# A change to a kernel

A Trainium2 kernel in Tile. Each change is traced through the code before it is run; then its result is given, and at the end why.

## The inputs

From the reference program:

~~~python
D_MODEL = 1024
BATCH = 1
SEQ = 1024
DEPTH = 2
DEC_BATCH = 8
DEC_SEQ = 8
PAST_LEN = 8192
PAGE_SIZE = 128
N_MIXERS = 2
N_CONV_LAYERS = (DEPTH + 1) // 2
N_SSM_LAYERS = DEPTH // 2
CONV_WIDTH = 31
GROUP_SIZE = 16
N_GROUPS = D_MODEL // GROUP_SIZE
STATE_DIM = 64
D_FF = int(math.ceil(8 * D_MODEL / 3 / 256)) * 256
EPS = 1e-6
DT_MIN = 1e-3
DT_MAX = 1e-1
kernel_name = "hybrid_conformer_conv_s5_decoder_step"
~~~

The reference program's inputs, by name, type and shape:

~~~text
x_prompt: float32 [1, 1024, 1024]
x_sample: float32 [8, 8, 1024]
cache_conv: float32 [1, 8, 30, 1024]
state_ssm_re: float32 [1, 8, 64, 64]
state_ssm_im: float32 [1, 8, 64, 64]
norm_mix: float32 [2, 1024]
norm_ffn: float32 [2, 1024]
norm_final: float32 [1024]
conv_w_pw1: float32 [1, 1024, 2048]
conv_b_pw1: float32 [1, 2048]
conv_w_dw: float32 [1, 31, 1024]
conv_b_dw: float32 [1, 1024]
conv_ln_g: float32 [1, 1024]
conv_ln_b: float32 [1, 1024]
conv_w_pw2: float32 [1, 1024, 1024]
ssm_lam_re: float32 [1, 64, 64]
ssm_lam_im: float32 [1, 64, 64]
ssm_log_dt: float32 [1, 64]
ssm_b_re: float32 [1, 64, 64, 16]
ssm_b_im: float32 [1, 64, 64, 16]
ssm_c_re: float32 [1, 64, 16, 64]
ssm_c_im: float32 [1, 64, 16, 64]
ssm_d: float32 [1, 1024]
ssm_w_glu: float32 [1, 1024, 2048]
ssm_b_glu: float32 [1, 2048]
ffn_w_gate: float32 [2, 1024, 2816]
ffn_w_up: float32 [2, 1024, 2816]
ffn_w_down: float32 [2, 2816, 1024]
~~~

## The kernel

This version passes the check below. Parts that the changes do not touch are left out, as marked.

~~~python
import math
from contextlib import ExitStack, contextmanager
import concourse.bass as bass
import concourse.tile as tile
from concourse import mybir
from concourse._compat import with_exitstack
F32 = mybir.dt.float32
F32R = mybir.dt.float32r
I32 = mybir.dt.int32
AF = mybir.ActivationFunctionType
ALU = mybir.AluOpType
P = 128
D = 1024
NFB = D // P
SEQ = 1024
NB, NS = 8, 8
L = 8
NCK = SEQ // L
NCOL = NB + NCK
NT = L * NCOL
DFF = 2816
NFF = DFF // P
W = 31
HIST = W - 1
WIN = HIST + NS
NM = 5
PADC = NM - 1
YLAG = 2
LAG = 2
G, C, PS = 64, 16, 64
GF = P // C
GU = GF // 2
NU = G // GU
TU = (0, 2)
NLV = 7
EPS = 1e-6
TB = 68
CH = ((0, 408), (408, 408), (816, 272))
HT, QT = NT // 2, NT // 4
NPR, NKP = NFF // 2, NFB // 2
K_GM0, K_GF0, K_GM1, K_GF1, K_GFIN = 0, 8, 16, 24, 32
K_B1V, K_B1G, K_BDW, K_LNG, K_LNB, K_BGV, K_BGG = 40, 48, 56, 64, 72, 80, 88
K_TAP = 96
K_DREP = K_TAP + NFB * W
K_GREP = K_DREP + G
K_MC = K_GREP + G
K_MJ = K_MC + C
K_SIG = K_MJ + L
K_KR, K_KI = K_SIG + 1, K_SIG + 2
K_ID = K_SIG + 4
K_RJ = K_ID + P
NK = K_RJ + P + L
@with_exitstack
def decoder_kernel(ctx: ExitStack, tc: tile.TileContext, A):
    nc = tc.nc
    V, S, PE, GP, SP = nc.vector, nc.scalar, nc.tensor, nc.gpsimd, nc.sync
    cpool = ctx.enter_context(tc.tile_pool(name="cpool", bufs=1))
    spool = ctx.enter_context(tc.tile_pool(name="spool", bufs=2))
    wpool = ctx.enter_context(tc.tile_pool(name="wpool", bufs=3))
    bpool = ctx.enter_context(tc.tile_pool(name="bpool", bufs=32))
    psum = ctx.enter_context(tc.tile_pool(name="psum", bufs=6, space=bass.MemoryType.PSUM))
    paux = ctx.enter_context(tc.tile_pool(name="paux", bufs=2, space=bass.MemoryType.PSUM))
    dram = ctx.enter_context(tc.tile_pool(name="dram", bufs=1, space=bass.MemoryType.DRAM))
    cst = cpool.tile([P, NK], F32, name="cst")
    ident = cst[:, K_ID : K_ID + P]
    ones = cpool.tile([P, P], F32, name="ones")
    GP.memset(ones, 1.0)
    def big(name, dt=F32):
        return bpool.tile([P, NT], dt, tag="big", name=name)
    def claim(t):
        GP.memset(t[:, :1], 0.0)
    @contextmanager
    def later(n):
        at = tc.cur_priority
        tc.cur_priority = at + n
        yield
        tc.cur_priority = at
    def col(k, i=0):
        return cst[:, k + i : k + i + 1]
    def mm_bank(name):
        return psum.tile([P, 512], F32, tag="mm", name=name)
    def aux_bank(name):
        return paux.tile([P, 512], F32, tag="aux", name=name)
    def banks(name):
        return [mm_bank(f"{name}_{i}") for i in range(3)]
    def fetch_weight(src, name):
        w = wpool.tile([P, D], F32, tag="w", name=name, bufs=3)
        SP.dma_start(w, src)
        return w, name
    def split_weight(w, name):
        wh = wpool.tile([P, D], F32R, tag="wg", name=f"{name}h", bufs=6)
        S.activation(wh, w, AF.Copy)
        wl = wpool.tile([P, D], F32R, tag="wg", name=f"{name}l", bufs=6)
        V.tensor_sub(wl, w, wh.bitcast(F32))
        return wh, wl
    def load_weight(src, name):
        return split_weight(*fetch_weight(src, name))
    def product(ps, w, wcols, x, first, last, chunks=range(len(CH))):
        wh, wl = w[0][:, wcols], w[1][:, wcols]
        for i, (a, b) in enumerate(((wh, x[0]), (wh, x[1]), (wl, x[0]))):
            for c in chunks:
                o, n = CH[c]
                PE.matmul(ps[c][:, :n], a, b[:, o : o + n], start=first and i == 0, stop=last and i == 2)
    def kcols(k):
        return slice(k * P, (k + 1) * P)
    def split_scaled(x, gain, name):
        h = big(f"{name}h", F32R)
        S.activation(h, x, AF.Copy, scale=gain)
        lo = big(f"{name}l", F32R)
        V.scalar_tensor_tensor(lo, x, gain, h.bitcast(F32), op0=ALU.mult, op1=ALU.subtract)
        return h, lo
    def split(x, name):
        h = big(f"{name}h", F32R)
        S.activation(h, x, AF.Copy)
        lo = big(f"{name}l", F32R)
        V.tensor_sub(lo, x, h.bitcast(F32))
        return h, lo
    def feature_sum(accs, o, n, scale, add, name):
        nb = n // TB
        ps = aux_bank(f"{name}ps")
        for c in range(nb):
            b = o + c * TB
            for i, acc in enumerate(accs):
                PE.matmul(
                    ps[:TB, c : c + 1], acc[:, b : b + TB], ones[:, 0:1], start=i == 0, stop=i == len(accs) - 1
                )
        s = spool.tile([TB, nb], F32, tag="st", name=f"{name}s", bufs=8)
        V.tensor_scalar(s, ps[:TB, :nb], scale, add, op0=ALU.mult, op1=ALU.add)
        return s
    def inv_sqrt(s, name, E=V, between=lambda: None):
        sh = list(s.shape)
        q, t = [spool.tile(sh, F32, tag="st", name=f"{name}{i}", bufs=8) for i in "qt"]
        V.tensor_scalar(q.bitcast(I32), s.bitcast(I32), -0.5, float(0x5F3759DF), op0=ALU.mult, op1=ALU.add)
        for _ in range(3):
# ... lines 135 to 144 left out
        return q
    def diagonal(q, o, n, name, place=big, E=V):
        dg = place(f"{name}dg")
        nb = n // TB
        E.tensor_mul(
            dg[:TB, :n].rearrange("p (c t) -> p c t", t=TB),
            ident[:TB, :TB].unsqueeze(1).to_broadcast([TB, nb, TB]),
            q[:, :nb].unsqueeze(2).to_broadcast([TB, nb, TB]),
        )
        return dg
    def spread(q, out, o, n, name, place=big, at=0):
        dg = diagonal(q, o, n, name, place)
        for i, (co, cn) in enumerate(CH):
            if o <= co < o + n:
                ps = aux_bank(f"{name}p{i}")
                PE.matmul(ps[:, :cn], ones[:TB], dg[:TB, co - o : co - o + cn], start=True, stop=True)
                S.activation(out[:, co - at : co - at + cn], ps[:, :cn], AF.Copy)
    def spread_steps(q, ps, o, n, name, E):
        dg = diagonal(q, o, n, name, E=E)
        for j in range(o // NCOL, (o + n) // NCOL):
            PE.matmul(
                ps[:, :NCOL],
                cst[:TB, K_RJ + L - j : K_RJ + L - j + P],
                dg[:TB, j * NCOL - o : (j + 1) * NCOL - o],
                start=o == HT and j == o // NCOL,
                stop=o == QT and j == (o + n) // NCOL - 1,
            )
    class SquareSum:
        def __init__(self, name, piece=big, pool=lambda fb, o: False):
            self.name, self.piece, self.pool, self.k = name, piece, pool, 0
            self.acc, self.begun = None, set()
        def add(self, x, fb, o=0, n=NT):
            c = slice(o, o + n)
            E = GP if self.pool(fb, o) else V
            if self.acc is None:
                self.acc = big(f"{self.name}acc")
            acc = self.acc[:, c]
            if o not in self.begun:
                self.begun.add(o)
                S.activation(acc, x[:, c], AF.Square)
            else:
                self.k += 1
                t = self.piece(f"{self.name}sq{self.k}")
                S.activation(t[:, :n], x[:, c], AF.Square)
                E.tensor_add(acc, acc, t[:, :n])
        def inv(self, o, n, E=V):
            nm = f"{self.name}_{o}"
            return inv_sqrt(feature_sum([self.acc], o, n, 1.0 / D, EPS, nm), nm, E)
# ... lines 193 to 195 left out
    for fb in range(NFB):
# ... lines 197 to 202 left out
    for fb in range(NFB):
# ... lines 204 to 206 left out
    ss = SquareSum("r0")
    for fb in range(NFB):
        ss.add(xt[fb], fb)
    q = ss.inv(0, NT)
    rs = big("rs")
    spread(q, rs, 0, NT, "rs")
    prev = cpool.tile([TB, NT // TB], F32, name="prev")
    V.tensor_copy(prev, q)
    ssm = {}
    def ssm_parameters():
# ... lines 217 to 222 left out
        def small(keep=False, w=1):
            if keep:
                n[0] += 1
                return cpool.tile(cp, F32, name=f"sk{n[0]}")
            place = next(p for p in scratch if p[1] + w <= NT // G)
            t, o = place
            place[1] = o + w
            return t[:, o * G : (o + w) * G]
# ... lines 231 to 257 left out
        V.tensor_scalar(q, q, magic, None, op0=ALU.subtract)
# ... lines 259 to 272 left out
        V.tensor_scalar(fh, fh, 768.0, None, op0=ALU.subtract)
# ... lines 274 to 276 left out
        zc = cpool.tile([P, NLV, G], F32, name="zc")
        zs = cpool.tile([P, NLV, G], F32, name="zs")
# ... lines 279 to 282 left out
        V.tensor_scalar(tq, tr, magic, None, op0=ALU.add)
        V.tensor_scalar(tq, tq, magic, None, op0=ALU.subtract)
# ... lines 285 to 288 left out
        V.tensor_scalar(tq, tr, magic, None, op0=ALU.add)
        V.tensor_scalar(tq, tq, magic, None, op0=ALU.subtract)
# ... lines 291 to 307 left out
        V.tensor_scalar(zsf, zsf, col(K_SIG), None, op0=ALU.mult)
# ... lines 309 to 312 left out
        V.tensor_scalar(nr, ar, 1.0, None, op0=ALU.subtract)
# ... lines 314 to 325 left out
        V.tensor_scalar(t1, cfi, col(K_KI), None, op0=ALU.mult)
        V.scalar_tensor_tensor(kcr, cfr, col(K_KR), t1, op0=ALU.mult, op1=ALU.add)
        V.tensor_scalar(t1, cfr, col(K_KI), None, op0=ALU.mult)
        V.scalar_tensor_tensor(kci, cfi, col(K_KR), t1, op0=ALU.mult, op1=ALU.subtract)
        def cmul(outr, outi, xr, xi):
            V.tensor_mul(t1, xr, ar)
            V.tensor_mul(t2, xi, ai)
            V.tensor_sub(outr, t1, t2)
            V.tensor_mul(t1, xr, ai)
            V.tensor_mul(t2, xi, ar)
            V.tensor_add(outi, t1, t2)
        Ar = cpool.tile([P, G, L + 1], F32, name="Ar")
        Ai = cpool.tile([P, G, L + 1], F32, name="Ai")
# ... lines 339 to 352 left out
        ed = dram.tile([2, C, L, G, P], F32, name="edup")
        ssm.update(Ar=Ar, Ai=Ai, m8=m8, zc=zc, zs=zs, kcr=kcr, kci=kci, p8=p8, q8=q8, e=e, et=et, ed=ed)
        for nm in ("v1", "w1", "tt", "tc", "ts"):
            ssm[nm] = [dram.tile([P, D], F32, name=f"st_{nm}{fb}") for fb in range(NFB)]
    def transpose_powers():
        e, et = ssm["e"], ssm["et"]
        for b in range(2):
            ps = aux_bank(f"et{b}")
            for j in range(4):
                jj = b * 4 + j
                PE.transpose(ps[:, j * P : (j + 1) * P], e[:, jj * P : (jj + 1) * P], ident)
            S.activation(et[:, b * 512 : (b + 1) * 512], ps, AF.Copy)
    def replicate_powers(c0, n):
        et, ed = ssm["et"], ssm["ed"]
        for c in range(c0, c0 + n):
            for r in range(2):
                S.dma_start(
                    ed[r, c].rearrange("j g h -> g j h"),
                    et[r * G : (r + 1) * G, : L * P].rearrange("g (j h) -> g j h", h=P),
                )
    def ssm_tables(pool, u):
        fb, half = u // 2, u % 2
# ... lines 375 to 377 left out
        def buf():
            n[0] += 1
            if pool is None:
                return big(f"b{u}_{n[0]}")[:, :576]
            return pool.tile([P, 576], F32, tag="b", name=f"b{u}_{n[0]}", bufs=5)
        def keep(t, kind):
            SP.dma_start(ssm[kind][fb][:, half * 512 : (half + 1) * 512], t[:, :512])
# ... lines 385 to 389 left out
        bw = bv[:, :512].rearrange("p (r g q) -> p r g q", r=2, q=PS)
        yield
        sb = [P, 2, GU, PS]
        V.tensor_mul(bw, bw, cst[:, K_GREP + g0 : K_GREP + g0 + GU].unsqueeze(1).unsqueeze(3).to_broadcast(sb))
# ... lines 394 to 402 left out
        else:
            bc = pool.tile([P, 5, GU, C], F32, tag="bc", name=f"bc{u}", bufs=1)
            xb = pool.tile([P, 3, GU, C], F32, tag="xb", name=f"xb{u}", bufs=1)
# ... lines 406 to 421 left out
        V.tensor_mul(x0, x0, bc[:, 4])
        xr = buf()
        S.activation(
            xr[:, :512].rearrange("p (g c j) -> p g c j", c=C, j=L),
            x0.unsqueeze(3).to_broadcast([P, GU, C, L]),
            AF.Copy,
        )
        yield
        ps = aux_bank(f"kr{u}")
        for g in range(GU):
            PE.matmul(ps[:, g * P : (g + 1) * P], xr[:, g * P : (g + 1) * P], wev[:, g, :, :L], start=True, stop=True)
        V.tensor_mul(
            dd,
# ... lines 435 to 442 left out
        V.tensor_scalar(tv, kv, col(K_MJ, 0), None, op0=ALU.mult)
# ... lines 444 to 448 left out
    def rotations(fb):
        gs = slice(fb * GF, (fb + 1) * GF)
        tcos, tsin, t1 = [big(f"rot{fb}_{i}") for i in range(3)]
        cv, sv, tmp = [t[:, :D].rearrange("p (g n) -> p g n", n=NCK) for t in (tcos, tsin, t1)]
        GP.tensor_copy(cv[:, :, 0], ssm["zc"][:, 0, gs])
        GP.tensor_copy(sv[:, :, 0], ssm["zs"][:, 0, gs])
        for lv in range(NLV):
            k = 1 << lv
# ... lines 457 to 461 left out
            ta = tmp[:, :, :k]
            GP.tensor_mul(c1, c0, ck)
            GP.tensor_mul(ta, s0, sk)
            GP.tensor_sub(c1, c1, ta)
            GP.tensor_mul(s1, s0, ck)
            GP.tensor_mul(ta, c0, sk)
            GP.tensor_add(s1, s1, ta)
        SP.dma_start(ssm["tc"][fb], tcos[:, :D])
        SP.dma_start(ssm["ts"][fb], tsin[:, :D])
    ASUM = {
# ... lines 472 to 479 left out
    BSUM = {
# ... lines 481 to 488 left out
    def operand(out, n, spec, get, E, temp):
        x = get(spec[0])
        if len(spec) > 1:
            t = temp()
            (E.tensor_add if spec[2] > 0 else E.tensor_sub)(t, x, get(spec[1]))
            x = t
        S.activation(out[:, :n], x, AF.Copy)
        V.tensor_sub(out[:, n : 2 * n], x, out[:, :n].bitcast(F32))
    def halfprod(ps, a, ac, an, b, first, last, subs=(0, 1), at=0):
        for i, (ah, bh) in enumerate(((0, 0), (0, 1), (1, 0))):
            for s in subs:
                bo = bh * HT + s * QT
                mm = PE.matmul(
                    ps[s - at][:, :QT],
                    a[:, ah * an + ac : ah * an + ac + P],
                    b[:, bo : bo + QT],
                    start=first and i == 0,
                    stop=last and i == 2,
                )
        return mm
    xd = [[dram.tile([P, NT], F32, name=f"xd{i}_{fb}") for fb in range(NFB)] for i in range(2)]
    td = [[dram.tile([P, 2, NT], F32, name=f"td{i}_{q}") for q in range(NPR)] for i in range(2)]
    class Mixed:
        def __init__(self, layer, gain, name, scale, pool):
            self.layer, self.gain, self.name, self.scale, self.pool = layer, gain, name, scale, pool
            self.k, self.xs, self.b, self.ratio = 0, [], {}, None
            self.ss = SquareSum(name, self.temp, lambda fb, o: fb < NFB - 2)
        def temp(self, nm=""):
            self.k += 1
            return self.pool.tile([P, HT], F32, tag="tmp", name=f"{self.name}t{self.k}", bufs=2)
        def feed(self, fb):
            x = xt[fb]
            SP.dma_start(xd[self.layer][fb], x)
            t = x if fb < NFB - 2 else big(f"{self.name}xs{fb}")
            squares = lambda: [self.ss.add(x, fb, o, HT) for o in (0, HT)]
            if t is x:
                squares()
            V.scalar_tensor_tensor(t, x, col(self.gain, fb), self.scale, op0=ALU.mult, op1=ALU.mult)
            self.xs.append(t)
            if fb % 2 and fb < NFB - 1:
                self.combine(4, fb // 2)
            if t is not x:
                squares()
        def combine(self, i, p):
            def get(w):
                return self.xs[2 * p + int(w[0]) - 1][:, (int(w[1]) - 1) * HT : int(w[1]) * HT]
            self.b[i, p] = big(f"{self.name}b{i}_{p}", F32R)
            operand(self.b[i, p], HT, BSUM[i], get, V if p == NKP - 1 or p % 2 and i != 4 else GP, self.temp)
        def some(self, i):
            for p in range(NKP):
                if (i, p) not in self.b:
                    self.combine(i, p)
        def before(self, i):
            if i == 4:
                self.some(4)
                self.some(2)
        def after(self, i, last):
            if i == 4:
                self.some(3)
                self.sums_after = last
            elif i == 2:
                with tc.issue_after(self.sums_after.ins):
                    q = self.ss.inv(0, NT)
                t = spool.tile([TB, NT // TB], F32, tag="st", name=f"{self.name}ratio", bufs=8)
                V.reciprocal(t, prev)
                V.tensor_mul(q, q, t)
                self.ratio = big(f"{self.name}r")
                with tc.issue_after(last.ins):
                    spread(q, self.ratio, 0, NT, f"{self.name}r")
                self.some(5)
# ... lines 559 to 561 left out
    def ffn_up(layer, name, mixed, tp, extra=None):
# ... lines 563 to 572 left out
        def seven(kind, q, c, done, first=False):
            raw = {}
            nm = f"{name}{kind}{q}"
            for k, h in enumerate((("11", "22"), ("21", "12"))):
                w = wpool.tile([P, D], F32, tag="w", name=f"{nm}_{k}", bufs=3)
                SP.dma_start(w, A[kind][layer, q, :, k * D : (k + 1) * D])
                for i, b in enumerate(h):
                    raw[b] = w[:, i * 512 : (i + 1) * 512]
            for i, share in shares.items():
                g = wpool.tile([P, D], F32R, tag="wg", name=f"{nm}a{i}", bufs=6)
                operand(g, 512, ASUM[i], raw.get, GP, lambda: tp.tile([P, 512], F32, tag="ws", name=f"{nm}s{i}", bufs=2))
                ps = [mm_bank(f"{nm}m{i}_{s}") for s in range(2)]
                if first:
                    mixed.before(i)
                for p in range(NKP):
                    mm = halfprod(ps, g, p * P, 512, comb[i, p], p == 0, p == NKP - 1)
                if first:
                    mixed.after(i, mm)
                for w, sign, begin, last in share:
                    for s in range(2):
                        t, m = c[w][:, s * QT : (s + 1) * QT], ps[s][:, :QT]
                        if begin:
                            S.activation(t, m, AF.Copy, scale=float(sign))
                        else:
                            (V.tensor_add if sign > 0 else V.tensor_sub)(t, t, m)
                    if last:
                        done(w)
        for q in range(NPR):
            t0, t1 = big(f"{name}t{q}_0"), big(f"{name}t{q}_1")
            c = {"11": t0[:, :HT], "12": t0[:, HT:], "21": t1[:, :HT], "22": t1[:, HT:]}
            def gated(w):
                o = (int(w[1]) - 1) * HT
                r = mixed.ratio[:, o : o + HT]
                GP.tensor_mul(c[w], c[w], r)
                S.activation(c[w], c[w], AF.Silu)
                GP.tensor_mul(c[w], c[w], r)
            seven("gate", q, c, gated, q == 0)
            if extra is not None:
                extra(2 * q)
            t = big(f"{name}u{q}")
            u = {"21": t[:, :HT], "12": t[:, HT:]}
            u.update({w: mixed.temp() for w in ("11", "22")})
            def product(w):
                (V if w[0] == "1" else GP).tensor_mul(c[w], c[w], u[w])
            seven("up", q, u, product)
            SP.dma_start(td[layer][q][:, 0], t0)
# ... lines 619 to 621 left out
    def ffn_down(layer, name, on_chunk, on_block, before_last, tp):
        order = (2, 4, 6, 1, 3, 5, 7)
        into = {
            4: (("21", 1), ("11", 1)),
            2: (("21", 1), ("22", -1)),
            6: (("22", 1),),
            1: (("11", 1), ("22", 1)),
            3: (("12", 1), ("22", 1)),
            5: (("12", 1), ("11", -1)),
            7: (("11", 1),),
        }
        NJ = NFB // 2
        kept = {}
        def raw(side, w, p, i):
            pp = p // 2
            key = (side, w, pp, i if side == "b" and w in ("12", "21") else 0)
            n = 512 if side == "a" else HT
            if key not in kept:
                t = kept[key] = big(f"{name}{side}{w}_{pp}_{i}")
                m = min(2, NPR - 2 * pp)
                if side == "a":
                    k = ("11", "22", "21", "12").index(w)
                    SP.dma_start(
                        t[:, : m * n].rearrange("p (t c) -> p t c", t=m),
                        A["down"][layer, k, 2 * pp : 2 * pp + m].rearrange("t p c -> p t c"),
                    )
                else:
                    for e in range(m):
                        par, o = int(w[0]) - 1, (int(w[1]) - 1) * HT
                        SP.dma_start(t[:, e * n : (e + 1) * n], td[layer][2 * pp + e][:, par, o : o + HT])
            return kept[key][:, (p % 2) * n : (p % 2 + 1) * n]
        def operands(i, p, ahead=False):
            if ahead and p >= 6:
                ga = big(f"{name}da{i}_{p}", F32R)
            else:
                ga = wpool.tile([P, D], F32R, tag="wg", name=f"{name}da{i}_{p}", bufs=6)
            if ahead and p >= 3:
                gb = big(f"{name}db{i}_{p}", F32R)
            else:
                gb = tp.tile([P, NT], F32R, tag="bg", name=f"{name}db{i}_{p}", bufs=3)
            nm = f"{name}d{i}_{p}"
            operand(
                ga, 512, ASUM[i], lambda w: raw("a", w, p, i), GP,
                lambda: tp.tile([P, 512], F32, tag="ws", name=f"{nm}s", bufs=2),
            )
            operand(
                gb, HT, BSUM[i], lambda w: raw("b", w, p, i), V,
                lambda: tp.tile([P, HT], F32, tag="bs", name=f"{nm}t", bufs=2),
            )
            return ga, gb
        def quarter(j, w):
            o = (int(w[1]) - 1) * HT
            return xr[2 * j + int(w[0]) - 1][:, o : o + HT]
        def collect(i, j, bank, s):
            for w, sign in into[i]:
                c = quarter(j, w)[:, s * QT : (s + 1) * QT]
                (V.tensor_add if sign > 0 else V.tensor_sub)(c, c, bank[:, :QT])
        def piece(nm):
            return tp.tile([P, HT], F32, tag="bs", name=nm, bufs=2)
        ss = SquareSum(f"{name}n", piece)
        def done(j, w, o=None, n=HT):
            fb = 2 * j + int(w[0]) - 1
            o = (int(w[1]) - 1) * HT if o is None else o
            if on_block is not None:
                on_block(fb, o, n)
            return fb, o
        xr = []
        for i in order[:-1]:
            ps = []
            for j in range(NJ):
                bank = mm_bank if j < 3 else aux_bank
                ps.append([bank(f"{name}d{i}_{j}_{s}") for s in range(2)])
            groups = [(0, 1)] + [(p,) for p in range(2, NPR - 2)] + [(NPR - 2, NPR - 1)]
            for g in groups:
                ops = [operands(i, p) for p in g]
                for j in range(NJ):
                    for p, (ga, gb) in zip(g, ops):
                        halfprod(ps[j], ga, j * P, 512, gb, p == 0, p == NPR - 1)
            if not xr:
                for fb in range(NFB):
                    xr.append(big(f"{name}xr{fb}"))
                    SP.dma_start(xr[fb], xd[layer][fb])
                xt[:] = xr
            for j in range(NJ):
                for s in range(2):
                    collect(i, j, ps[j][s], s)
                if i == 4:
                    done(j, "21")
                if i == 3:
                    fb, o = done(j, "22")
                    ss.add(xr[fb], fb, o, HT)
                if i == 5:
                    fb, o = done(j, "12")
                    ss.add(xr[fb], fb, o, HT)
        for j in range(NJ):
            for s in range(2):
                ss.add(xr[2 * j + 1], 2 * j + 1, s * QT, QT)
        if before_last is not None:
            before_last()
        i = order[-1]
        after = iter(())
        ops = []
        def chunk(o):
            nonlocal after
            before, after = after, on_chunk(ss, o, QT)
            for _ in before:
                pass
        chunk(HT)
        chunk(HT + QT)
        for s in range(2):
            bank = [mm_bank(f"{name}d{i}_{j}_{s}") for j in range(NJ)]
            if s == 0:
                for p in range(NPR):
                    ops.append(operands(i, p, True))
                    for j in range(NJ):
                        halfprod([bank[j]], ops[p][0], j * P, 512, ops[p][1], p == 0, p == NPR - 1, (s,), s)
                    next(after, None)
            for j in range(NJ):
                if s == 1:
                    for p in range(NPR):
                        halfprod([bank[j]], ops[p][0], j * P, 512, ops[p][1], p == 0, p == NPR - 1, (s,), s)
                    next(after, None)
                collect(i, j, bank[j], s)
                fb, o = done(j, "11", s * QT, QT)
                ss.add(xr[fb], fb, o, QT)
            chunk(s * QT)
        for _ in after:
            pass
    yt = []
    with tc.tile_pool(name="conv", bufs=2) as cv:
        def pointwise(fb):
            if fb == 0:
                wv, wg = first_w
            else:
                wv = load_weight(A["pw1"][fb], f"pv{fb}")
                wg = load_weight(A["pw1"][NFB + fb], f"pg{fb}")
            pv, pg = banks(f"pv{fb}"), banks(f"pg{fb}")
            if fb == 0:
                for k in range(NFB):
                    product(pv, wv, kcols(k), xn[k], k == 0, k == NFB - 1)
                    product(pg, wg, kcols(k), xn[k], k == 0, k == NFB - 1)
            else:
                for p, w in ((pv, wv), (pg, wg)):
                    for k in range(NFB):
                        product(p, w, kcols(k), xn[k], k == 0, k == NFB - 1)
            v, sg = big(f"v{fb}"), big(f"sg{fb}")
            for p, (o, n) in zip(pv, CH):
                V.tensor_mul(v[:, o : o + n], p[:, :n], rs[:, o : o + n])
            for p, (o, n) in zip(pg, CH):
                V.tensor_mul(sg[:, o : o + n], p[:, :n], rs[:, o : o + n])
            S.activation(sg, sg, AF.Sigmoid, bias=col(K_B1G, fb))
            V.scalar_tensor_tensor(v, v, col(K_B1V, fb), sg, op0=ALU.add, op1=ALU.mult)
            return v
        def toeplitz(wr, fb, q):
            shp = [P, 2 * NM, C, L]
            t = cv.tile(shp, F32, tag="tz", name=f"tz{fb}_{q}", bufs=3)
            (V if fb >= NFB - 2 and q % 2 else GP).tensor_mul(
                t,
                wr[:, q * 2 * NM : (q + 1) * 2 * NM].unsqueeze(2).to_broadcast(shp),
                cst[:, K_MC : K_MC + C].unsqueeze(1).unsqueeze(3).to_broadcast(shp),
            )
            return t
        def relayout(fb, v):
            f0 = slice(fb * P, (fb + 1) * P)
            vj = v.rearrange("p (j n) -> p j n", n=NCOL)
            vs = dram.tile([P, L, NCK], F32, name=f"vs{fb}")
            SP.dma_start(vs, vj[:, :, NB:])
            u = big(f"u{fb}")
            uv = u[:, : GF * (PADC + NCK)].rearrange("p (g n) -> p g n", g=GF)
            GP.memset(uv[:, :, :PADC], 0.0)
            SP.dma_start(uv[:, :, PADC:], vs.rearrange("(g c) j n -> (c j) g n", g=GF))
            tail = cv.tile([P, L, 4], F32, tag="tail", name=f"tail{fb}")
            V.tensor_copy(tail, vj[:, :, NCOL - 4 :])
            SP.dma_start(A["vtail"][f0], tail)
            win = cv.tile([P, NB, WIN], F32, tag="win", name=f"win{fb}")
# ... lines 797 to 806 left out
            wr = cv.tile([P, GF * NM, L], F32, tag="wr", name=f"wr{fb}")
            SP.dma_start(wr, A["wrep"][fb])
            return uv, wr, y
        def depthwise(fb, uv, wr, y):
            yu = big(f"yu{fb}")
            yuv = yu[:, : GF * NCK].rearrange("p (g n) -> p g n", g=GF)
            ys = dram.tile([P, L, NCK], F32, name=f"ys{fb}")
# ... lines 814 to 853 left out
        def deviations(fb):
            V.scalar_tensor_tensor(yt[fb], yt[fb], col(K_BDW, fb), ln["c"], op0=ALU.add, op1=ALU.subtract)
            if fb == 0:
                S.activation(ln["q"], yt[fb], AF.Square)
            else:
                t = big(f"lnd{fb}")
                S.activation(t, yt[fb], AF.Square)
                V.tensor_add(ln["q"], ln["q"], t)
        staged, ln = [], {}
        silu = spool.tile([P, 1], F32, tag="silu", name="silu", bufs=1)
        GP.memset(silu, 0.0)
        for fb in range(NFB + LAG):
            if fb == 1:
                with later(400):
                    ssm_parameters()
            if 2 <= fb < 4:
# ... lines 870 to 872 left out
            if fb < NFB:
                staged.append(relayout(fb, pointwise(fb)))
            if 2 <= fb < NFB:
                rotations(fb - 2)
            if fb >= LAG:
                k = fb - LAG
                evac = depthwise(k, *staged[k])
                yt.append(staged[k][2])
                if k > 0:
                    with tc.issue_after(evac.ins):
                        moments(k - 1)
    with tc.tile_pool(name="lnp", bufs=2) as lp:
        def chunk_tile(tag, name, bufs=2):
            return lp.tile([P, CH[0][1]], F32, tag=tag, name=name, bufs=bufs)
# ... lines 887 to 896 left out
        def sums(o, n):
            nb = n // TB
            ps = aux_bank(f"ln{o}")
            for i, x in enumerate((ln["s"], ln["q"])):
                for k in range(nb):
                    at = i * nb + k
                    b = o + k * TB
                    mm = PE.matmul(ps[:TB, at : at + 1], x[:, b : b + TB], ones[:, 0:1], start=True, stop=True)
                    if o > 0 or i + k > 0:
                        tc.keep_in_program_order(mm)
            var, sm = [lp.tile([TB, nb], F32, tag="ls", name=f"ls{o}_{i}", bufs=6) for i in range(2)]
            V.tensor_scalar(sm, ps[:TB, :nb], 1.0 / D, None, op0=ALU.mult)
            V.tensor_scalar(var, ps[:TB, nb : 2 * nb], 1.0 / D, EPS, op0=ALU.mult, op1=ALU.add)
            return var, sm
        def scales(o, n, var, sm, between):
            sq = lp.tile(list(sm.shape), F32, tag="lm", name=f"lm{o}", bufs=2)
            V.tensor_mul(sq, sm, sm)
            V.tensor_sub(var, var, sq)
            between()
            q = inv_sqrt(var, f"lv{o}", between=between)
            V.tensor_mul(sm, sm, q)
            out = []
            for nm, t in (("r", q), ("m", sm)):
                out.append(chunk_tile(f"ln{nm}", f"ln{nm}{o}", 2))
                spread(t, out[-1], o, n, f"l{nm}{o}", lambda x: chunk_tile("dg", x), o)
            return out
        yn = [(big(f"n{fb}h", F32R), big(f"n{fb}l", F32R)) for fb in range(NFB)]
        def apply(o, n, lr, lm):
            c = slice(o, o + n)
            def low(fb):
                h, lo = yn[fb]
                V.tensor_sub(lo[:, c], yt[fb][:, c], h[:, c].bitcast(F32))
            last = [None, None]
            for fb in range(NFB):
                y = yt[fb][:, c]
                if fb > 1:
                    with tc.issue_after(last[fb % 2].ins):
                        V.tensor_mul(y, y, lr[:, :n])
                else:
                    V.tensor_mul(y, y, lr[:, :n])
                last[fb % 2] = V.tensor_sub(y, y, lm[:, :n])
                S.activation(y, y, AF.Silu, bias=col(K_LNB, fb), scale=col(K_LNG, fb))
                S.activation(yn[fb][0][:, c], y, AF.Copy)
                if fb > 0:
                    low(fb - 1)
                yield
            low(NFB - 1)
        work = iter(())
        stats = [sums(o, n) for o, n in CH]
        for (o, n), st in zip(CH, stats):
            pair = scales(o, n, *st, lambda: next(work, None))
            for _ in work:
                pass
            work = apply(o, n, *pair)
        for _ in work:
            pass
    xt = []
    with ExitStack() as st:
        mix, tp, tab = [st.enter_context(tc.tile_pool(name=nm, bufs=2)) for nm in ("mix0", "up0", "tab")]
        ahead = 3
        p2w = [load_weight(A["pw2"][fb], f"pw2_{fb}") for fb in range(ahead)]
        p2p = [[None] * len(CH) for _ in range(ahead)]
        for ci in range(len(CH)):
            for fb in range(ahead):
                p2p[fb][ci] = mm_bank(f"p2_{fb}_{ci}")
            for k in range(NFB):
                for fb in range(ahead):
                    product(p2p[fb], p2w[fb], kcols(k), yn[k], k == 0, k == NFB - 1, (ci,))
            if ci == 0:
                for fb in range(NFB):
                    xt.append(big(f"xr{fb}"))
                    SP.dma_start(xt[fb], A["xT"][fb * P : (fb + 1) * P])
            for fb in range(ahead):
                o, n = CH[ci]
                V.tensor_add(xt[fb][:, o : o + n], xt[fb][:, o : o + n], p2p[fb][ci][:, :n])
        scale0 = big("scale0")
        spread(prev, scale0, 0, NT, "scale0")
        mixed = Mixed(0, K_GF0, "f0", scale0, mix)
        for fb in range(ahead):
            mixed.feed(fb)
        for fb in range(ahead, NFB):
            t = xt[fb]
            w = load_weight(A["pw2"][fb], f"pw2_{fb}")
# ... lines 980 to 984 left out
            mixed.feed(fb)
            if fb < ahead + 2:
                rotations(NFB - 2 + fb - ahead)
            if fb == ahead:
                for u in range(TU[0], TU[1]):
                    with later(1000):
                        for _ in ssm_tables(tab, u):
                            pass
        def tables(f):
            if f < NU - TU[1]:
                for _ in ssm_tables(tab, f + TU[1]):
                    pass
        ffn_up(0, "f0", mixed, tp, tables)
    stash = {}
    def load_stash(fb):
        stash[fb] = {}
        for nm in ("v1", "w1", "tt", "tc", "ts"):
            if fb >= 3 and nm in ("tc", "ts"):
                t = wpool.tile([P, D], F32, tag="wg", name=f"ld_{nm}{fb}", bufs=6)
            else:
                t = big(f"ld_{nm}{fb}")
            SP.dma_start(t[:, :D], ssm[nm][fb])
            stash[fb][nm] = t
    hs = [dram.tile([P, L, NCOL], F32, name=f"hs{fb}") for fb in range(NFB)]
    rsu = cpool.tile([P, NCOL], F32, name="rsu")
    step_ps = []
    def store_x(fb, o, n):
        js = slice(o // NCOL, (o + n) // NCOL)
        SP.dma_start(hs[fb][:, js], xt[fb][:, o : o + n].rearrange("p (j n) -> p j n", n=NCOL))
    def step_scales(ss, o, n):
        E = V if o == QT else GP
        q = ss.inv(o, n, E)
        V.tensor_copy(prev[:, o // TB : (o + n) // TB], q)
        yield
        yield
        if not step_ps:
            step_ps.append(aux_bank("steps"))
        spread_steps(q, step_ps[0], o, n, f"steps{o}", E)
    with tc.tile_pool(name="down0", bufs=2) as tp:
        ffn_down(0, "f0", step_scales, store_x, lambda: load_stash(0), tp)
    yn = []
    su = {}
    def load_u(fb):
        su[fb] = big(f"su{fb}").rearrange("p (g n) -> p g n", g=GF)
        return SP.dma_start(su[fb], hs[fb].rearrange("(g c) j n -> (c j) g n", g=GF))
    with tc.tile_pool(name="ssm", bufs=6) as sm:
        s0 = sm.tile([P, G, NB], F32, tag="s0", name="s0", bufs=1)
        pend = sm.tile([P, G, NB], F32, tag="pend", name="pend", bufs=1)
        fc = sm.tile([P, G], F32, tag="fc", name="fc", bufs=1)
        fs = sm.tile([P, G], F32, tag="fs", name="fs", bufs=1)
        def swapped(fb):
            if fb == 0:
                for h in range(2):
                    x = su[fb][:, h * GU : (h + 1) * GU]
                    V.tensor_mul(x, x, step_ps[0][:, :NCOL].unsqueeze(1).to_broadcast([P, GU, NCOL]))
                V.tensor_copy(rsu, step_ps[0][:, :NCOL])
            else:
                GP.tensor_mul(su[fb], su[fb], rsu.unsqueeze(1).to_broadcast([P, GF, NCOL]))
            st = stash[fb]
            v1 = st["v1"][:, :D].rearrange("p (g h q) -> p g h q", h=2, q=PS)
            v1s = big(f"v1s{fb}")
            v1x = v1s[:, :D].rearrange("p (g h q) -> p g h q", h=2, q=PS)
# ... lines 1047 to 1053 left out
        def state_inputs(fb, hf):
            st, uv = stash[fb], su[fb]
            pst = aux_bank(f"pq{fb}_{hf}")
            p1 = [mm_bank(f"p1_{fb}_{hf}_{pr}") for pr in range(2)]
            halves[fb, hf] = p1, pst
            for k in range(GU):
                gl = hf * GU + k
                p1v = p1[k // 2][:, : 2 * NCOL].rearrange("p (g n) -> p g n", g=2)
                PE.matmul(
                    p1v[:, k % 2], st["v1v"][:, gl].rearrange("p h q -> p (h q)"), uv[:, gl], start=True, stop=True
                )
                PE.matmul(
                    pst[:, k * NCK : (k + 1) * NCK],
                    st["v1x"][:, gl].rearrange("p h q -> p (h q)"),
                    uv[:, gl, NB:],
                    start=True,
                    stop=True,
                )
        def states(fb, hf):
# ... lines 1073 to 1079 left out
            rot, rt, cw = [sm.tile([P, 576], F32, tag="r", name=f"r{fb}_{hf}_{i}") for i in range(3)]
# ... lines 1081 to 1108 left out
            halves[fb, hf] = cwv, swv
        def outputs(fb, hf, yu):
            st, uv = stash[fb], su[fb]
            cwv, swv = halves.pop((fb, hf))
            for pr in range(2):
                py = (mm_bank if pr == 0 else aux_bank)(f"py{fb}_{hf}_{pr}")
                pyv = py[:, : 2 * NCOL].rearrange("p (g n) -> p g n", g=2)
                for i in range(2):
                    k = pr * 2 + i
                    gl = hf * GU + k
                    gc = slice(gl * P, (gl + 1) * P)
                    PE.matmul(pyv[:, i], st["tt"][:, gc], uv[:, gl], start=True, stop=False)
                    PE.matmul(pyv[:, i], st["w1"][:, gc], cwv[:, k, :NCOL], start=False, stop=False)
                    PE.matmul(pyv[:, i], st["w1s"][:, gc], swv[:, k, :NCOL], start=False, stop=True)
                gl = hf * GU + pr * 2
                S.activation(yu[:, gl * NCOL : (gl + 2) * NCOL], py[:, : 2 * NCOL], AF.Gelu_apprx_tanh)
        gs = [dram.tile([P, L, NCOL], F32, name=f"gs{fb}") for fb in range(NFB)]
        def store_y(fb, yu):
            S.dma_start(gs[fb].rearrange("(g c) i n -> (c i) g n", g=GF), yu.rearrange("p (g n) -> p g n", g=GF))
        def load_y(fb):
            y = big(f"sy{fb}")
            SP.dma_start(y.rearrange("p (j n) -> p j n", j=L), gs[fb])
            return y
        def halved(fb, y):
            h, lo = big(f"g{fb}h", F32R), big(f"g{fb}l", F32R)
            S.activation(h, y, AF.Copy)
            GP.tensor_sub(lo, y, h.bitcast(F32))
            return h, lo
        first = load_u(0)
        swapped(0)
        with tc.issue_after(first.ins):
            load_stash(1)
            load_u(1)
# ... lines 1142 to 1147 left out
        for fb in range(NFB):
# ... lines 1149 to 1154 left out
            for hf in range(2):
# ... lines 1156 to 1158 left out
                elif fb + 1 < NFB:
                    state_inputs(fb + 1, 0)
                outputs(fb, hf, yu)
            store_y(fb, yu)
            if fb + 2 < NFB:
                swapped(fb + 2)
            if fb > 0:
                yn.append(halved(fb - 1, y))
            if fb >= YLAG:
                product(pg0, wg0, kcols(fb - YLAG), yn[fb - YLAG], fb == YLAG, False)
        yn.append(halved(NFB - 1, load_y(NFB - 1)))
        fx = sm.tile([P, G], F32, tag="fx", name="fx", bufs=1)
        for i in range(2):
# ... lines 1172 to 1174 left out
        s0x = sm.tile([P, G, NB], F32, tag="s0x", name="s0x", bufs=1)
# ... lines 1176 to 1182 left out
    with ExitStack() as st:
        mix, tp = [st.enter_context(tc.tile_pool(name=nm, bufs=2)) for nm in ("mix1", "up1")]
        xt = []
        for fb in range(NFB):
            t = big(f"xg{fb}")
            SP.dma_start(t, hs[fb].rearrange("p j n -> p (j n)"))
            xt.append(t)
            wv = load_weight(A["glu"][fb], f"gv{fb}")
            if fb == 0:
                wg, pg, done = wg0, pg0, NFB - YLAG
            else:
                wg, pg, done = load_weight(A["glu"][NFB + fb], f"gg{fb}"), banks(f"gg{fb}"), 0
            pv = banks(f"gv{fb}")
            for k in range(done):
                if fb == 0:
                    product(pv, wv, kcols(k), yn[k], k == 0, False)
                else:
                    product(pg, wg, kcols(k), yn[k], k == 0, k == NFB - 1)
            for k in range(done, NFB):
                product(pg, wg, kcols(k), yn[k], k == 0, k == NFB - 1)
            for k in range(done if fb == 0 else 0, NFB):
                product(pv, wv, kcols(k), yn[k], k == 0, k == NFB - 1)
            sg = big(f"gs_{fb}")
            for p, (o, n) in zip(pg, CH):
                S.activation(sg[:, o : o + n], p[:, :n], AF.Sigmoid, bias=col(K_BGG, fb))
            for p, (o, n) in zip(pv, CH):
                V.scalar_tensor_tensor(
                    sg[:, o : o + n], p[:, :n], col(K_BGV, fb), sg[:, o : o + n], op0=ALU.add, op1=ALU.mult
                )
            V.tensor_add(xt[fb], xt[fb], sg)
            if fb == 0:
                scale1 = big("scale1")
                spread(prev, scale1, 0, NT, "scale1")
                mixed = Mixed(1, K_GF1, "f1", scale1, mix)
            mixed.feed(fb)
        ffn_up(1, "f1", mixed, tp)
    def finish(ss, o, n):
        q = ss.inv(o, n)
        yield
        def place(nm):
            return fin.tile([P, HT], F32, tag="bs", name=nm, bufs=2)
        dg = diagonal(q, o, n, f"fin{o}", place)
        ps = aux_bank(f"fin{o}")
        PE.matmul(ps[:, :n], ones[:TB], dg[:TB, :n], start=True, stop=True)
        rs = place(f"fin{o}r")
        S.activation(rs[:, :n], ps[:, :n], AF.Copy)
        share = {HT: 4, HT + QT: 4, 0: 2}.get(o, 1)
        w = 2 if o == QT else 4
        yield
        for fb0 in range(0, NFB, w):
            y = big(f"o{fb0}_{o}")[:, : w * n].rearrange("p (f n) -> p f n", f=w)
            for k in range(w):
                fb = fb0 + k
                if fb < share:
                    tc.keep_in_program_order(
                        S.activation(y[:, k], xt[fb][:, o : o + n], AF.Copy, scale=col(K_GFIN, fb))
                    )
                    GP.tensor_mul(y[:, k], y[:, k], rs[:, :n])
                else:
                    V.scalar_tensor_tensor(
                        y[:, k], xt[fb][:, o : o + n], col(K_GFIN, fb), rs[:, :n], op0=ALU.mult, op1=ALU.mult
                    )
            out = A["yT"][fb0 * P : (fb0 + w) * P, o : o + n].rearrange("(f p) n -> p f n", p=P)
            SP.dma_start(out, y)
            yield
    with tc.tile_pool(name="down1", bufs=2) as fin:
        ffn_down(1, "f1", finish, None, None, fin)
_OUT = {
    "yT": (D, NT),
    "vtail": (D, L, 4),
    "vwin": (D, NB, WIN),
    "stp": (P, G),
    "sts": (P, G, NB),
}
def _layout(i):
# ... lines 1258 to 1263 left out
    def blocks(w):
        k, n = w.shape
        return w.reshape(k // P, P, n // P, P).transpose(2, 1, 0, 3).reshape(n // P, P, k)
# ... lines 1267 to 1270 left out
    def paired(w):
        w = w.reshape(-1, 2, P, w.shape[1] // (2 * P), 2, P)
        return [w[:, k, :, :, m] for m, k in quarters]
    def up(w):
        return np.stack([q.transpose(2, 1, 0, 3) for q in paired(w)], axis=2).reshape(NPR, P, 4 * NKP * P)
    a["gate"] = np.stack([up(w) for w in i["ffn_w_gate"]])
    a["up"] = np.stack([up(w) for w in i["ffn_w_up"]])
    a["down"] = np.stack([np.stack(paired(w)).reshape(4, NPR, P, D // 2) for w in i["ffn_w_down"]])
    def feat(v):
        return v.reshape(-1, P).T
# ... lines 1281 to 1297 left out
    def per_channel(v):
        return np.repeat(v.reshape(G, C).T, L, axis=0)
# ... lines 1300 to 1317 left out
    def states(v):
        return np.concatenate([v.T, v.T], axis=0)
# ... lines 1320 to 1332 left out
def _unlayout(r, cache):
    import numpy as np
    y = r["yT"].reshape(D, L, NCOL)
    y_sample = y[:, :, :NB].transpose(2, 1, 0)
    y_prompt = y[:, :, NB:].transpose(2, 1, 0).reshape(1, SEQ, D)
    tail = r["vtail"].transpose(2, 1, 0).reshape(4 * L, D)[4 * L - HIST :]
    win = r["vwin"].transpose(1, 2, 0)[:, NS:]
    stp = r["stp"].reshape(2, PS, G).transpose(0, 2, 1)
    sts = r["sts"].reshape(2, PS, G, NB).transpose(0, 3, 2, 1)
    out = (y_prompt, y_sample, tail[None, None], win[None], stp[0][None, None], stp[1][None, None], sts[0][None], sts[1][None])
    return tuple(np.ascontiguousarray(o) for o in out)
def kernel(**inputs):
# ... lines 1345 to 1349 left out
    arrays = _layout({k: _np.asarray(v) for k, v in inputs.items()})
    nc = _bacc.Bacc("TRN2", target_bir_lowering=False, num_devices=1)
    aps = {}
    for k, v in arrays.items():
        aps[k] = nc.dram_tensor(f"in_{k}", v.shape, _mybir.dt.from_np(v.dtype), kind="ExternalInput").ap()
    for k, shape in _OUT.items():
        aps[k] = nc.dram_tensor(f"out_{k}", shape, F32, kind="ExternalOutput").ap()
    with _tile.TileContext(nc, schedule_with_timeline_sim=True) as tc:
        decoder_kernel(tc, aps)
    r = _run(nc, [{f"in_{k}": v for k, v in arrays.items()}], core_ids=[0])
# ... lines 1360 to 1362 left out
~~~

## The check

Each version is built for the chip and then run in the instruction-level simulator with its race detector on. The run must end, and the outputs must be finite and agree with the reference within bounds. A version can fail by a data race, a semaphore race, a deadlock, NaN or inf, wrong values, a read of memory that it has not written, or a refusal by the build. The simulator fills memory that was never written with NaN and refuses most reads of bytes that still belong to an earlier tile. Tile gives a tile its slot at its first write; tiles of one tag take their slots in the order in which the code first writes them, while other ready work may be reordered; a deadlock over slots is found when the kernel is built. The race detector takes semaphore waits and drains, with what follows from them, as order. Queue order serves between TensorE's matmuls and transposes, except in the row-tile case below; on another engine it does not order a compute instruction's write after an earlier compute instruction's read, whatever the distance. It also counts as data races, when nothing orders them, two engines on one PSUM bank and 32-partition quadrant, reads included; two matmuls from different row tiles of one tiling mode into one bank and quadrant; and two Pool instructions in which different Q7 cores both read or both write the same 16 partitions, the cores being counted from each operand's start partition. A wait on an engine's compute instruction covers its earlier compute instructions. Most reads of SBUF or PSUM bytes last written under another tensor's name are refused, padding included.

## Change 1, to the kernel above

~~~diff
--- before.py
+++ after.py
@@ -650,12 +650,13 @@
                         par, o = int(w[0]) - 1, (int(w[1]) - 1) * HT
                         SP.dma_start(t[:, e * n : (e + 1) * n], td[layer][2 * pp + e][:, par, o : o + HT])
             return kept[key][:, (p % 2) * n : (p % 2 + 1) * n]
-        def operands(i, p, ahead=False):
-            if ahead and p >= 6:
+        def operands(i, p):
+            last = i == order[-1]
+            if last and p > 2:
                 ga = big(f"{name}da{i}_{p}", F32R)
             else:
                 ga = wpool.tile([P, D], F32R, tag="wg", name=f"{name}da{i}_{p}", bufs=6)
-            if ahead and p >= 3:
+            if last and p < NPR - 3:
                 gb = big(f"{name}db{i}_{p}", F32R)
             else:
                 gb = tp.tile([P, NT], F32R, tag="bg", name=f"{name}db{i}_{p}", bufs=3)
@@ -665,7 +666,7 @@
                 lambda: tp.tile([P, 512], F32, tag="ws", name=f"{nm}s", bufs=2),
             )
             operand(
-                gb, HT, BSUM[i], lambda w: raw("b", w, p, i), V,
+                gb, HT, BSUM[i], lambda w: raw("b", w, p, i), GP if last and p % 2 else V,
                 lambda: tp.tile([P, HT], F32, tag="bs", name=f"{nm}t", bufs=2),
             )
             return ga, gb
@@ -678,14 +679,14 @@
                 (V.tensor_add if sign > 0 else V.tensor_sub)(c, c, bank[:, :QT])
         def piece(nm):
             return tp.tile([P, HT], F32, tag="bs", name=nm, bufs=2)
-        ss = SquareSum(f"{name}n", piece)
+        ss = SquareSum(f"{name}n", piece, lambda fb, o: o >= HT or fb % 2)
         def done(j, w, o=None, n=HT):
             fb = 2 * j + int(w[0]) - 1
             o = (int(w[1]) - 1) * HT if o is None else o
             if on_block is not None:
                 on_block(fb, o, n)
             return fb, o
-        xr = []
+        xr, early, begun = [], [], {}
         for i in order[:-1]:
             ps = []
             for j in range(NJ):
@@ -693,23 +694,30 @@
                 ps.append([bank(f"{name}d{i}_{j}_{s}") for s in range(2)])
             groups = [(0, 1)] + [(p,) for p in range(2, NPR - 2)] + [(NPR - 2, NPR - 1)]
             for g in groups:
-                ops = [operands(i, p) for p in g]
+                ops = begun.pop(i) if i in begun else [operands(i, p) for p in g]
                 for j in range(NJ):
                     for p, (ga, gb) in zip(g, ops):
                         halfprod(ps[j], ga, j * P, 512, gb, p == 0, p == NPR - 1)
+                if i == order[-2] and g[0] >= 5:
+                    early.append(operands(order[-1], len(early)))
+                if i == order[-2] and g[0] == 2:
+                    for j in range(NJ):
+                        ss.add(xr[2 * j + 1], 2 * j + 1, HT, HT)
             if not xr:
                 for fb in range(NFB):
                     xr.append(big(f"{name}xr{fb}"))
                     SP.dma_start(xr[fb], xd[layer][fb])
                 xt[:] = xr
+            k = order[order.index(i) + 1]
+            if k != order[-1]:
+                begun[k] = [operands(k, p) for p in groups[0]]
             for j in range(NJ):
                 for s in range(2):
                     collect(i, j, ps[j][s], s)
                 if i == 4:
                     done(j, "21")
                 if i == 3:
-                    fb, o = done(j, "22")
-                    ss.add(xr[fb], fb, o, HT)
+                    done(j, "22")
                 if i == 5:
                     fb, o = done(j, "12")
                     ss.add(xr[fb], fb, o, HT)
@@ -719,34 +727,49 @@
         if before_last is not None:
             before_last()
         i = order[-1]
-        after = iter(())
-        ops = []
-        def chunk(o):
-            nonlocal after
-            before, after = after, on_chunk(ss, o, QT)
-            for _ in before:
+        ops = early
+        gens = []
+        def follow(k, mm):
+            with tc.issue_after(mm.ins):
+                next(gens[k], None)
+        def begin(o, mm):
+            gens.append(on_chunk(ss, o, QT))
+            follow(-1, mm)
+        def outputs(k):
+            for _ in gens[k]:
                 pass
-        chunk(HT)
-        chunk(HT + QT)
-        for s in range(2):
-            bank = [mm_bank(f"{name}d{i}_{j}_{s}") for j in range(NJ)]
-            if s == 0:
-                for p in range(NPR):
-                    ops.append(operands(i, p, True))
-                    for j in range(NJ):
-                        halfprod([bank[j]], ops[p][0], j * P, 512, ops[p][1], p == 0, p == NPR - 1, (s,), s)
-                    next(after, None)
+        bank = [mm_bank(f"{name}d{i}_{j}_0") for j in range(NJ)]
+        for p in range(NPR):
+            if p >= len(ops):
+                ops.append(operands(i, p))
             for j in range(NJ):
-                if s == 1:
-                    for p in range(NPR):
-                        halfprod([bank[j]], ops[p][0], j * P, 512, ops[p][1], p == 0, p == NPR - 1, (s,), s)
-                    next(after, None)
-                collect(i, j, bank[j], s)
-                fb, o = done(j, "11", s * QT, QT)
-                ss.add(xr[fb], fb, o, QT)
-            chunk(s * QT)
-        for _ in after:
-            pass
+                mm = halfprod([bank[j]], ops[p][0], j * P, 512, ops[p][1], p == 0, p == NPR - 1, (0,))
+            if p in (5, 6):
+                begin(HT + (p - 5) * QT, mm)
+            if p in (8, 9):
+                follow(p - 8, mm)
+        def end(j, s):
+            collect(i, j, bank[j], s)
+            fb, o = done(j, "11", s * QT, QT)
+            ss.add(xr[fb], fb, o, QT)
+        for j in range(NJ):
+            end(j, 0)
+        bank = [mm_bank(f"{name}d{i}_{j}_1") for j in range(NJ)]
+        for j in range(NJ):
+            for p in range(NPR):
+                mm = halfprod([bank[j]], ops[p][0], j * P, 512, ops[p][1], p == 0, p == NPR - 1, (1,), 1)
+            if j < NJ - 1:
+                end(j, 1)
+            if j == 0:
+                begin(0, mm)
+            if j == 1:
+                follow(2, mm)
+                outputs(0)
+                outputs(1)
+        end(NJ - 1, 1)
+        begin(QT, mm)
+        outputs(2)
+        outputs(3)
     yt = []
     with tc.tile_pool(name="conv", bufs=2) as cv:
         def pointwise(fb):
@@ -1016,7 +1039,6 @@
         q = ss.inv(o, n, E)
         V.tensor_copy(prev[:, o // TB : (o + n) // TB], q)
         yield
-        yield
         if not step_ps:
             step_ps.append(aux_bank("steps"))
         spread_steps(q, step_ps[0], o, n, f"steps{o}", E)
@@ -1224,7 +1246,7 @@
         dg = diagonal(q, o, n, f"fin{o}", place)
         ps = aux_bank(f"fin{o}")
         PE.matmul(ps[:, :n], ones[:TB], dg[:TB, :n], start=True, stop=True)
-        rs = place(f"fin{o}r")
+        rs = big(f"fin{o}r")
         S.activation(rs[:, :n], ps[:, :n], AF.Copy)
         share = {HT: 4, HT + QT: 4, 0: 2}.get(o, 1)
         w = 2 if o == QT else 4
~~~

### Trace

1. Hunks in order.
 - `operands`: the `ahead` argument goes. For i = 7, `ga` is `big` when p > 2 and `gb` is `big` when p < 8; otherwise tags `wg` (6) and `bg` (3). Odd p of i = 7 adds its b side on GP.
 - `SquareSum`: gains a pool predicate.
 - Loop over `order[:-1]`: `begun` traces the next product's first operands before `collect`. `early` traces i = 7 operands inside i = 5. The odd-row squares at HT move from i = 3 into i = 5.
 - Tail: the s loop is unrolled, with `begin`, `follow`, `outputs` and `issue_after`.
 - `step_scales`: loses one `yield`.
 - `finish`: `rs` moves from `bs` to `big`.

2. Pool predicate: `o >= HT or fb % 2` selects GP for `E.tensor_add(acc, acc, t[:, :n])`. All three operands are SBUF tiles starting at partition 0. The Trainium skill bars GpSimd from PSUM, and no PSUM operand appears. The GP form of `operand` adds raw SBUF tiles into a `bs` tile, which is also legal.

3. Are the moved squares taken from final values? `into` writes "22" for 2, 6, 1 and 3, so it is final after i = 3. The new `ss.add(xr[2 * j + 1], 2 * j + 1, HT, HT)` runs in i = 5 at g = (2,), after the collects of 3 were traced. Product 5 touches only "12" and "11", so the odd rows are untouched. The first call (fb 1, o = 544) finds HT outside `self.begun` and writes `acc` by Square; fb 3, 5 and 7 add; then fb 0, 2, 4 and 6 add after "12" completes. For o = 0 and 272 the odd rows still come first, from the retained loop ("21" is final after 4). Every acc column is written before it is accumulated.

4. `begun` by hand. At i = 2, k = 4 and `begun[4]` holds p = 0, 1. Entering i = 4, the first g pops it and later groups take the else branch. At i = 5, k = 7 is skipped. NPR = 11 gives groups (0,1), (2)…(8), (9,10). `g[0] >= 5` holds for 5, 6, 7, 8 and 9, so `early` gets p = 0..4. In the tail `ops = early`, and `p >= len(ops)` appends 5..10. Indices agree.

5. Slots of `wg`, `bg` and `bs`. `early` keeps ga0..2 in `wg` to the end; i = 5 needs at most two more for (9,10), so 5 of 6. gb8..10 occupy the three `bg` slots, asked for after the last `bg` use of i = 5. `bs` carries operand sums, square pieces and, in layer 1, the `dg` tiles. Each is consumed by work traced before the second tile after it. The reader of `dg` at p = 8 follows the p = 8 product, whose own `bs` sum precedes `dg`.

6. Slots of `big` (32) in i = 5. ASUM and BSUM are left out; `into` is the ordinary seven-product scheme, which implies 7 = (12 − 22)(21 + 22) and 5 = (11 + 12)·22, and the counts rest on that. After g = 5: a12 3, a11 3, a22 6, b22 6, xr 8, acc 1 = 27. Early p = 0 adds gb and b21: 29. After g = 6 and early p = 1: 31, and then pair 0 frees four. After g = 8 and early p = 3: 31, then 27. After (9,10) and early p = 4: 29. It stays within 32.

7. Does `load_stash(0)` in layer 0 break this? Live then: raw tiles of pairs 2..5 for a12, a22 and b22 = 12, b21 1, xr 8, acc 1, gb0..4 5, ga3..4 2 = 29. Five stash tiles make 34. The fourth must wait, and ga5 stands behind it in the tag. What frees a slot without ga5? `(E.tensor_add if spec[2] > 0 else E.tensor_sub)(t, x, get(spec[1]))` for p = 5 writes a `ws` tile and is the last reader of a12 and a22 pair 2. It can run, and frees two. The matching `bs` sum frees b22 and b21 pair 2. Then stash, ga5 and gb5 fit: 8 + 1 + 5 + 6 + 3 + 9 = 32.

8. Next trip, p = 6: ga6 needs a slot. Pair 3 of a is last read by the sums of p = 6 and p = 7, two `ws` tiles, and `ws` has two slots (that of p = 5 is free once ga5 is written). Two `big` slots return; ga6 makes 31 and b21 pair 3 makes 32. The two `bs` sums then free b22 and b21 pair 3: 30; gb6 31, ga7 32. gb7 waits for the `ws` sums of 8 and 9, which take the slots of 6 and 7; then gb7 31, ga8 32. b21 pair 4 waits for the sum of p = 10, which takes the slot of 8 and is pair 5's only reader: 30, then 31.

9. Last trips: `dg` for HT makes 32 at worst, and its readers follow the p = 8 product, already supplied by ga8 and gb8. The p = 9 sum frees b22 and b21 pair 4. At the end, gb 8, ga 8, xr 8, acc 1 and stash 5 total 30, leaving room for each later `dg`. No wait closes on itself, although ready work must run ahead of blocked first writes.

10. Layer 1 has no stash: 25 plus three `rs` plus a `y` tile stays below 32. `rs[:, :n]` is written by the activation under its own name before `y` reads it; the wider remainder is not read.

11. PSUM. `mm` holds four banks for s = 0. The s = 1 banks take two spare slots and then those which `end(j, 0)` emptied earlier in the code. `aux` serves the feature sums at p = 5 and 6; at p = 8 `steps` takes one slot for good, leaving one for the later sums.

12. Generators. HT begins at p = 5, HT + QT at p = 6, and both read acc columns completed in i = 5. `follow(0)` and `follow(1)` run at p = 8 and 9. `begin(0, mm)` comes after `end(j, 0)` for all j, so columns 0..271 are complete. QT begins after `end(NJ - 1, 1)`. With one `yield`, `step_scales` stops after `prev`, then spreads; the spread order is HT, HT + QT, 0, QT, matching `start=o == HT` and `stop=o == QT`. Those matmuls share TensorE and one bank, and the Trainium skill states that MATMULs complete in program order. `finish` has two stops before its blocks; `outputs` drains all four, so every yT column is stored.

13. `issue_after` points only to earlier matmuls, p = 5 at the earliest, and none of these depends on a norm. In layer 0 `store_x` still follows each completed quarter.

14. Weighing: values, indices and bank order hold. The riskiest point is `big` in layer 0 around the stash, where demand in code order exceeds 32. It is closed by the operand sum into `ws`, which releases raw tiles before `ga` needs a slot. inv_sqrt is partly left out and unchanged. The forecast is a pass, with a slot deadlock as the leading alternative.

Verdict before the run: it passes the check (chance of passing: 73 in 100).

### Result

The version passed the check.

## Why change 1 passed

A near version deadlocked:

~~~text
DeadlockException: Deadlock detected!
Tile f1d7_2_1_24790 (needed by I-24923, InstMatmult from kernel.py::501) is waiting for a slot of tag 'mm' of pool 'psum' (bufs=6); all of that tag's slots are held by f1d7_0_0_24518, f1d7_0_1_24788, f1d7_1_0_24519, f1d7_1_1_24789, f1d7_2_0_24520, f1d7_3_0_24521.
Tile f1d7_10t_24756 (needed by I-24757, InstTensorTensor from kernel.py::493) is waiting for a slot of tag 'bs' of pool 'down1' (bufs=2); all of that tag's slots are held by fin544r_24718, fin816r_24746.
If the tiles on a line above must be live at the same time, raise bufs= for their tag or give some of them another tag.
[cut]
~~~

From that version to this one (the hunks that bear on the fault; 7 others are left out):

~~~diff
--- before.py
+++ after.py
@@ -758,12 +763,11 @@
             if j == 0:
                 begin(0, mm)
-                outputs(0)
             if j == 1:
                 follow(2, mm)
+                outputs(0)
                 outputs(1)
-            if j == 2:
-                outputs(2)
         end(NJ - 1, 1)
         begin(QT, mm)
+        outputs(2)
         outputs(3)
     yt = []
@@ -1243,5 +1247,5 @@
         ps = aux_bank(f"fin{o}")
         PE.matmul(ps[:, :n], ones[:TB], dg[:TB, :n], start=True, stop=True)
-        rs = place(f"fin{o}r")
+        rs = big(f"fin{o}r")
         S.activation(rs[:, :n], ps[:, :n], AF.Copy)
         share = {HT: 4, HT + QT: 4, 0: 2}.get(o, 1)
~~~

The tail could most easily have broken on layer 1's two-slot `bs` tag. In `finish`, `rs` lives from the `follow` call until `outputs` drains its generator, and each p still needs a `bs` slot for the operand sum that feeds `gb`.

In the near version, `rs = place(f"fin{o}r")` took `bs`. The message prints both slots held by fin544r and fin816r, while f1d7_10t waits. Those tiles are written at p = 8 and 9. Their readers come from `outputs(0)` and `outputs(1)`, which the code calls after the p = 10 operands. The `mm` line follows from this: with p = 10 unsupplied the four s = 0 banks cannot finish, and two s = 1 banks fill the other slots. Why the readers could not run ahead is not in the printed part of the message; `tc.keep_in_program_order` on their ACT copies is a likely cause.

Here `rs = big(f"fin{o}r")` moves the long-lived tile out. What remains in `bs` is short-lived: the sum, the square piece and `dg`, each read by instructions traced right after it. The rule is in the message: tiles that must live together need more bufs or another tag. The later `outputs` calls in this version lengthen the life of `rs`, so that line matters more; no run of `bs` with those calls is shown.

On a chip. No chip run of this version is shown, and a pass in the simulator leaves that open.

The trace in hindsight. The forecast was right. Steps 5 and 10 decide it, but only in part: step 5 lists `bs` without `rs`, and step 10 checks who writes `rs` and its room in `big`, without saying that it had to leave `bs`. Step 14 ranks layer 0's `big` riskiest; the near run failed in layer 1's `bs`. The recounts hold: 27, 29, 31 and 29 in step 6, 29 and 32 in step 7, 30 in step 9. Step 10's 25 is 8 + 8 + 8 + 1, the state after the operands, and omits raw tiles still live when the first `rs` is written. Steps 6 to 9 rest on the left-out ASUM and BSUM; the pass settles that no slot cycle exists, not each count.

To carry over. When a software-pipelined tail suspends a generator, check for each tile it holds across the suspension that operands traced before its reader do not need more slots of the same tag than the held tiles leave.
